# A change to a kernel

A Trainium2 kernel in Tile. Each change is traced through the code before it is run; then its result is given, and at the end why.

## The inputs

From the reference program:

~~~python
D_MODEL = 1024
BATCH = 1
SEQ = 256
DEPTH = 2
MEM_LEN = 256
HEAD_DIM = 64
DIFF_HEADS = 4
DIFF_QK = 32
DIFF_V = 2 * DIFF_QK
MLA_HEADS = 4
MLA_Q_RANK = 256
MLA_KV_RANK = 128
MLA_NOPE = 64
MLA_ROPE = 32
MLA_V = 64
SWA_Q_HEADS = 8
SWA_KV_HEADS = 2
SWA_GROUP = SWA_Q_HEADS // SWA_KV_HEADS
SWA_WINDOW = 128
D_MIX = DIFF_HEADS * DIFF_V + MLA_HEADS * MLA_V + SWA_Q_HEADS * HEAD_DIM
IN_SIZES = [DIFF_HEADS * 2 * DIFF_QK, DIFF_HEADS * 2 * DIFF_QK, DIFF_HEADS * DIFF_V,
            MLA_Q_RANK, MLA_KV_RANK, MLA_ROPE,
            SWA_Q_HEADS * HEAD_DIM, SWA_KV_HEADS * HEAD_DIM, SWA_KV_HEADS * HEAD_DIM]
D_IN = sum(IN_SIZES)
IN_SPLITS = [int(v) for v in np.cumsum(IN_SIZES)[:-1]]
X_HEADS = 4
X_HEAD_DIM = D_MODEL // X_HEADS
D_FF = -(-8 * D_MODEL // (3 * 256)) * 256
N_ALIBI = DIFF_HEADS + SWA_Q_HEADS
QBLK = 128
ROPE_THETA = 10000.0
EPS = 1e-6
CTX_LEN = 256
GRID_W = 64
N_HEADS = 16
HEAD_DIM_2 = D_MODEL // N_HEADS
D_FF_2 = 2816
N_MIXERS = 2
def setup_inputs(seed=0):
    out = dict(first_inputs(seed))
    for name, value in second_inputs(seed + 1).items():
        if name != "x":
            out[name + "_2"] = value
    return out
def setup_inputs(seed=0):
    import zlib
    import numpy as np
    out = dict(_drawn_inputs(seed))
    spreads = {}
    factors = {'g_mix_post': 2.783,
     'diff_head_g': 3.191,
     'mla_q_norm_g': 8.0,
     'mla_kv_norm_g': 8.0,
     'g_x_pre': 3.321,
     'g_x_post': 3.268,
     'g_ffn_pre': 3.0,
     'g_ffn_post': 4.174,
     'ctx_2': 200.0,
     'ada_b_2': 3.881,
     'na_rpb_2': 64.0,
     'c_ctx_2': 8.0}
    for name, (base, spread) in spreads.items():
        noise = np.random.default_rng([zlib.crc32(name.encode()), seed]).standard_normal(out[name].shape)
        drawn = base * np.exp(spread * noise) if base else spread * noise
        out[name] = jnp.asarray(drawn.astype(out[name].dtype))
    for name, factor in factors.items():
        out[name] = (out[name] * factor).astype(out[name].dtype)
    return out
~~~

## The kernel

This version passes the check below. Parts that the changes do not touch are left out, as marked.

~~~python
import math
from contextlib import ExitStack, contextmanager
import numpy as np
import concourse.bass as bass
import concourse.tile as tile
from concourse import mybir
from concourse._compat import with_exitstack
F32 = mybir.dt.float32
F32R = mybir.dt.float32r
BF16 = mybir.dt.bfloat16
I32 = mybir.dt.int32
AF = mybir.ActivationFunctionType
# ... lines 13 to 16 left out
P = 128
D = 1024
S = 256
NT = S // P
KD = D // P
DFF = 2816
DEPTH = 2
EPS = 1e-6
BIG = 1e30
ALPHA = (2.0 * DEPTH) ** 0.25
UNIT = 1024
# ... lines 28 to 34 stand in the diff
C_ID = 0
C_INV = C_ID + 128
C_DSC = C_INV + 16
# ... lines 38 to 77 left out
    return a, b
def urgent(f):
    def g(self, *args, **kw):
# ... lines 81 to 86 stand in the diff
        self.z = [[alloc([P, 4, S], name, F32R) for _ in range((nk + 3) // 4)] for _ in range(2)]
    def tok(self, k, t):
        return [z[k // 4][:, k % 4, t * P:(t + 1) * P] for z in self.z]
    def all(self, k):
        return [z[k // 4][:, k % 4] for z in self.z]
    def group(self, g, n, t):
        i, o = divmod(g, 4)
        return [z[i][:, o:o + n, t * P:(t + 1) * P] for z in self.z]
class Net:
    def __init__(self, ctx, tc, a):
# ... lines 97 to 99 left out
        self.pw = pool("w", bufs=NW)
        self.pwh = pool("wh", bufs=NH)
        self.pr = pool("r", bufs=NR)
        self.pf = pool("f", bufs=NF)
        self.pt = pool("gt", bufs=NP)
# ... lines 105 to 108 left out
        self.pc = pool("c", bufs=1)
# ... lines 110 to 112 left out
        self.ca = self.pc.tile([P, C_A], F32, name="ca")
        self.id = self.pc.tile([P, P], F32, name="id")
        self.one = self.pc.tile([P, P], F32, name="one")
        nc.gpsimd.memset(self.one, 1.0)
        self.pw5 = self.pc.tile([P, 4], F32, name="pw5")
        nc.gpsimd.memset(self.pw5, -0.5)
        self.x = [self.pc.tile([P, D], F32, name=f"x{t}") for t in range(NT)]
        self.tasks = []
# ... lines 121 to 126 stand in the diff
        self.ftag = tag
        for _ in range(n):
            if self.tasks:
                f = self.tasks.pop(0)[1]
                f()
                if f.__name__ == "load":
                    self.tasks.pop(0)[1]()
    def flush(self, key, tag="ps"):
        while any(t[0] == key for t in self.tasks):
            self.fill(1, tag)
    def slip(self, n=1):
# ... lines 138 to 143 stand in the diff
    @contextmanager
    def in_order(self):
        ins = self.nc.cur_bb.bb.instructions
        n = len(ins)
        yield
        last = {}
# ... lines 150 to 166 stand in the diff
    def r(self, shape=(P, D), name="r", dt=F32):
        return self.pr.tile(list(shape), dt, tag="r", name=self.nm(name))
    def h(self, shape, name="h", dt=F32):
        return self.ph.tile(list(shape), dt, tag="h", name=self.nm(name))
    def f(self, shape, name="f", dt=F32):
        return self.pf.tile(list(shape), dt, tag="f", name=self.nm(name))
    def junk(self):
        return self.pj.tile([P, D], BF16, tag="junk", name=self.nm("junk"))
# ... lines 175 to 181 stand in the diff
        return self.pp[tag].tile([P, 512], F32, tag=tag, name=self.nm(name))
    def bcast_row(self, src, name="g"):
        t = self.pg.tile([P, D], F32, tag="g", name=self.nm(name))
# ... lines 185 to 191 stand in the diff
    def split_w(self, w, kt, ncols, gc=None, alloc=None):
# ... lines 193 to 199 stand in the diff
        if gc is None:
            self.behind(nc.scalar.copy(H[:, 0:n], w[:, 0:n]))
            self.behind(nc.vector.tensor_tensor(out=L[:, 0:n], in0=w[:, 0:n], in1=H[:, 0:n], op=ALU.subtract))
        else:
            for k in range(kt):
                sl = slice(k * ncols, (k + 1) * ncols)
                g = self.gcol[:, gc + k:gc + k + 1]
                nc.scalar.activation(out=H[:, sl], in_=w[:, sl], func=AF.Copy, scale=g)
                nc.vector.scalar_tensor_tensor(out=L[:, sl], in0=w[:, sl], scalar=g, in1=H[:, sl], op0=ALU.mult,
                                               op1=ALU.subtract)
        return [z[:, 0:n].rearrange("p (k f) -> p k f", k=kt) for z in (H, L)]
    def unit(self, src, kt, ncols, gc=None, alloc=None):
        return self.split_w(self.load_w(src, kt, ncols), kt, ncols, gc, alloc)
    def mm3(self, out, lhs, rhs, start, stop):
        nc = self.nc
        nc.tensor.matmul(out, lhsT=lhs[0], rhs=rhs[0], start=start, stop=False)
        nc.tensor.matmul(out, lhsT=lhs[0], rhs=rhs[1], start=False, stop=False)
        nc.tensor.matmul(out, lhsT=lhs[1], rhs=rhs[0], start=False, stop=stop)
# ... lines 218 to 221 left out
    def to_hT(self, src, hT, t, mod=None, halves=(0, 1)):
        nc = self.nc
        for g in [4 * c for c in halves]:
            b = self.ps("tr", "pa")
            for k in range(4):
                nc.tensor.transpose(b[:, k * P:(k + 1) * P], src[:, (g + k) * P:(g + k + 1) * P], self.id)
            bv = b.rearrange("p (k q) -> p k q", k=4)
            if mod is not None:
                m = self.h([P, 4, P], "mod")
                for k in range(4):
                    A, B = mod[0][:, g + k:g + k + 1], mod[1][:, g + k:g + k + 1]
                    if g == 0:
                        nc.vector.tensor_scalar(out=m[:, k], in0=bv[:, k], scalar1=A, scalar2=B, op0=ALU.mult,
                                                op1=ALU.add)
                    else:
                        nc.scalar.activation(out=m[:, k], in_=bv[:, k], func=AF.Identity, scale=A, bias=B)
                bv = m
            self.hl(hT.group(g, 4, t), bv)
    def xstat(self, banks, lhs, src, c0, ncols, K, toks=(0, 1), last=0, lo=None, gc=None, nxt=None):
# ... lines 241 to 243 left out
        def part(i, g, u, cs=None):
            for k in range(g[1]):
                kk = g[0] + k
                for c in cs or range(nb):
                    cw = min(512, ncols - c * 512)
                    o = lo[i] if lo else 0
                    self.mm3(banks[i][c][:, o:o + cw], lhs(kk, toks[i]), [z[:, k, c * 512:c * 512 + cw] for z in u],
                             kk == 0, kk == K - 1)
        load = lambda g, alloc=None: self.unit(src[g[0] * P:(g[0] + g[1]) * P, c0:c0 + ncols], g[1], ncols,
                                               None if gc is None else gc + g[0], alloc)
        n = max(0, len(groups) - last)
        for g in groups[:n]:
            u = load(g)
            for i in range(len(toks)):
                part(i, g, u)
        held = [(g, load(g, self.hold(i))) for i, g in enumerate(groups[n:])]
        if nxt:
            self.nxt = nxt()
        for i in range(len(toks)):
# ... lines 263 to 270 stand in the diff
                for k0 in range(0, KD, kp)]
    def wstat(self, rhs, units, j, out):
        ks = [(k0 + k, u, k) for k0, kt, u in units for k in range(kt)]
        for i, (kk, u, k) in enumerate(ks):
            self.mm3(out, [z[:, k, j * P:(j + 1) * P] for z in u], rhs(kk), i == 0, i == len(ks) - 1)
    def rstd(self, ms, n, mult=None, add=None):
        nc = self.nc
        r = self.s(n, "rstd")
        m = self.s(n, "mse")
        if mult is not None:
            nc.gpsimd.tensor_scalar(out=m, in0=ms, scalar1=mult, scalar2=EPS, op0=ALU.mult, op1=ALU.add)
        elif add is not None:
            nc.gpsimd.tensor_scalar(out=m, in0=ms, scalar1=add, scalar2=EPS, op0=ALU.add, op1=ALU.add)
        else:
            nc.gpsimd.tensor_scalar(out=m, in0=ms, scalar1=EPS, scalar2=None, op0=ALU.add)
# ... lines 286 to 296 stand in the diff
        return self.rstd(ms, NT)
    def row_of(self, cols, r=None):
        nc = self.nc
        b = self.ps("row", "pa")
        for t in range(NT):
            d = self.h([P, P], "diag")
            nc.vector.tensor_scalar(out=d, in0=self.id, scalar1=cols[:, t:t + 1], scalar2=None, op0=ALU.mult)
# ... lines 304 to 308 left out
    def rms_post(self, banks, g):
        nc = self.nc
        for t in range(NT):
            ms = self.s(2, "ms")
            for c in range(2):
                sl = slice(c * 512, (c + 1) * 512)
                nc.scalar.activation(out=self.junk()[:, sl], in_=banks[t][c], func=AF.Square,
                                     scale=1.0 / 32, accum_out=ms[:, c:c + 1])
                nc.vector.tensor_tensor(out=banks[t][c], in0=banks[t][c], in1=g[:, sl], op=ALU.mult)
            r = self.rstd(ms[:, 0:1], 1, add=ms[:, 1:2])
            for c in range(2):
                sl = slice(c * 512, (c + 1) * 512)
                nc.vector.scalar_tensor_tensor(out=self.x[t][:, sl], in0=banks[t][c], scalar=r, in1=self.x[t][:, sl],
                                               op0=ALU.mult, op1=ALU.add)
    def proj_out(self, lhs, src, K, last=LAST, nxt=None):
        banks = [[self.ps("acc") for _ in range(2)] for _ in range(NT)]
        self.xstat(banks, lhs, src, 0, D, K, (0, 1), last, nxt=nxt)
        return banks
    def gate_unit(self, w_in, c, k0, gc=None):
        w = self.pw.tile([P, UNIT], F32, tag="w", name=self.nm("w"))
        wv = w.rearrange("p (k g f) -> p k g f", k=2, g=2)
        for i in range(2):
            self.nc.sync.dma_start(out=wv[:, :, i],
                                   in_=w_in[k0 * P:(k0 + 2) * P, i * DFF + c * 256:i * DFF + c * 256 + 256]
                                   .rearrange("(k p) f -> p k f", p=P))
        return self.split_w(w, 2, 512, None if gc is None else gc + k0)
    def gate_up(self, hT, w_in, c, rs=None, gc=None, tag="pf", first=None, mid=None):
        nc = self.nc
        bs = [self.ps("gu", tag) for _ in range(NT)]
        def part(k0, u, t):
            for k in range(2):
                self.mm3(bs[t], hT.tok(k0 + k, t), [z[:, k] for z in u], k0 + k == 0, k0 + k == KD - 1)
        if first:
            for t in range(NT):
                for i, u in enumerate(first):
                    part(2 * i, u, t)
        for k0 in range(2 * len(first or ()), KD, 2):
            u = self.gate_unit(w_in, c, k0, gc)
            for t in range(NT):
# ... lines 348 to 374 stand in the diff
            for c in cs:
                self.mm3(acc[t][c], [z[:, k % 2, t * P:(t + 1) * P] for z in gT],
                         [z[:, 0, c * 512:(c + 1) * 512] for z in u], k == 0, k == DFF // P - 1)
# ... lines 378 to 424 stand in the diff
        self.sin = self.pc.tile([P, NT, 16], F32, name="sin")
        ang = self.s(32, "ang")
        n = self.s(32, "angn")
        for t in range(NT):
            nc.vector.tensor_scalar(out=ang[:, t * 16:(t + 1) * 16], in0=self.ca[:, C_INV:C_INV + 16],
                                    scalar1=pf[:, t:t + 1], scalar2=None, op0=ALU.mult)
        magic = 12582912.0
        nc.vector.tensor_scalar(out=n, in0=ang, scalar1=1.0 / (2 * math.pi), scalar2=magic, op0=ALU.mult, op1=ALU.add)
        nc.vector.tensor_scalar(out=n, in0=n, scalar1=magic, scalar2=None, op0=ALU.subtract)
# ... lines 434 to 436 left out
        for c in (p1, p2, p3):
            nc.vector.scalar_tensor_tensor(out=ang, in0=n, scalar=-c, in1=ang, op0=ALU.mult, op1=ALU.add)
        pi = float(np.nextafter(np.float32(math.pi), np.float32(0)))
        nc.vector.tensor_scalar(out=ang, in0=ang, scalar1=pi, scalar2=-pi, op0=ALU.min, op1=ALU.max)
        nc.scalar.activation(out=self.sin.rearrange("p t f -> p (t f)"), in_=ang, func=AF.Sin)
# ... lines 442 to 448 stand in the diff
        nc.sync.dma_start(out=pr, in_=a["positions"].broadcast_to([P, S]))
        mask = self.h([P, NT, S], "swam")
        nc.sync.dma_start(out=mask, in_=a["const_b"][:, 0:512].rearrange("p (t s) -> p t s", t=NT))
        di = self.h([P, NT, S], "disti", I32)
        for t in range(NT):
            nc.gpsimd.tensor_tensor(out=di[:, t], in0=pr, in1=self.posc[:, t:t + 1].broadcast_to([P, S]), op=ALU.subtract)
        nc.scalar.activation(out=self.dist[:, 0], in_=di, func=AF.Abs)
        nc.gpsimd.tensor_tensor(out=self.dist[:, 1], in0=self.dist[:, 0], in1=mask, op=ALU.add)
    def exp_t(self, out, in_, mn, acc):
# ... lines 458 to 460 left out
        b = self.ps("tr", "pa")
# ... lines 462 to 474 left out
    def pair(self, src, dst, pr, ts=(0, 1)):
        nc = self.nc
        b = self.ps("tr", "pa")
# ... lines 478 to 481 left out
        sl = slice(ts[0] * P, (ts[-1] + 1) * P)
# ... lines 483 to 496 left out
    def l1(self, shape, name):
        return self.pl.tile(list(shape), F32, tag=name, name=self.nm(name))
    def mix(self, l):
        nc, a = self.nc, self.a
# ... lines 501 to 512 stand in the diff
        nc.sync.dma_start(out=gm[:, 384:448], in_=a["diff_head_g"][l:l + 1].broadcast_to([P, 64]))
        lp = self.h([P, 4, 32], "lp")
# ... lines 515 to 519 left out
        bv = [self.ps("val") for _ in range(NT)]
        for k0 in range(0, KD, 2):
# ... lines 522 to 558 left out
            tr = self.ps("tr", "pa")
# ... lines 560 to 591 left out
        mv = self.l1([P, NT, 256], "mv")
# ... lines 593 to 624 left out
                tr = self.ps("tr", "pa")
# ... lines 626 to 660 left out
            b = self.ps("ms", "pf")
# ... lines 662 to 762 left out
        def turn(key):
            pts = []
            for p in st[key]:
                pt = self.h([P, 512], "pt")
                self.transpose_p(p, pt)
                pts.append(pt)
            st[key] = pts
# ... lines 770 to 782 left out
        banks = self.proj_out(mT.tok, a["w_out"][l], KD)
# ... lines 784 to 818 left out
        ts = [("mem0", start)]
# ... lines 820 to 825 left out
        w_in, w_out = a["ffn_w_in_2"][0, 0], a["ffn_w_out_2"][0, 0]
        def load():
            self.craw = [self.f([P, D], "ctx") for _ in range(NT)]
            for t in range(NT):
                nc.sync.dma_start(out=self.craw[t], in_=a["ctx_2"][0, t * P:(t + 1) * P, :])
# ... lines 831 to 837 left out
        def up(c):
            self.cgT = self.gate_T(self.gate_up(self.cT, w_in, c, tag=self.ftag))
# ... lines 840 to 862 left out
        ts = [("ctx", start)]
# ... lines 864 to 868 left out
        hT = HT(self, "hT")
        rs = self.rms_pre(self.x, hT)
# ... lines 871 to 928 left out
        banks = self.proj_out(oT.tok, a["w_xo"][l], KD)
# ... lines 930 to 933 left out
        hT = HT(self, "hT")
        r = self.rms_pre(self.x, hT)
        rs = self.s(NT, "rh"), self.s(NT, "rr")
# ... lines 937 to 939 left out
        banks = self.ffn(hT, a["w_ffn_in"][l], a["w_ffn_out"][l], rs, 48 + 8 * l)
# ... lines 941 to 947 left out
        b = self.ps("tr", "pa")
# ... lines 949 to 954 left out
        b = self.ps("tr", "pa")
# ... lines 956 to 961 left out
        b = self.ps("tr", "pa")
# ... lines 963 to 971 left out
    def ada_bias(self, l):
        nc, a = self.nc, self.a
        r = self.ha([72, P], "adab")
        nc.sync.dma_start(out=r, in_=a["ada_b_2"][l].rearrange("(k p) -> k p", p=P))
        b = self.ps("tr", "pa")
        nc.tensor.transpose(b[:, 0:72], r, self.id[0:72, 0:72])
        for v in range(2):
            nc.vector.tensor_copy(self.mcol[l][:, v], b[:, 0:72])
    def ada_parts(self, l, ch):
        nc, a = self.nc, self.a
# ... lines 982 to 987 stand in the diff
            for i in range(2):
                k = 2 * u + i
                wk = w[:, i * 512:(i + 1) * 512]
                for v in vs:
                    sc = self.sc[:, k, v:v + 1]
                    if k == 0:
                        nc.vector.tensor_scalar(out=acc[v], in0=wk, scalar1=sc, scalar2=None, op0=ALU.mult)
                    else:
                        nc.vector.scalar_tensor_tensor(out=acc[v], in0=wk, scalar=sc, in1=acc[v], op0=ALU.mult,
                                                       op1=ALU.add)
            if u == 3:
                acc.append(self.par.tile([P, 32], F32, tag="adar", name=self.nm("adar")))
                for v in vs:
                    t = self.ha([P, 512], "adat")
                    nc.vector.transpose(out=t, in_=acc[v])
                    nc.vector.tensor_reduce(out=acc[-1][:, v * 16:(v + 1) * 16],
                                            in_=t.rearrange("p (b j) -> p b j", j=32), axis=AX.X, op=ALU.add)
# ... lines 1005 to 1017 left out
        b = self.ps("tr", "pa")
# ... lines 1019 to 1026 left out
    def ada_tasks(self):
        for l in range(DEPTH):
            ts = [((l, 0), lambda l=l: self.ada_bias(l))]
# ... lines 1030 to 1037 left out
    def gate(self, l, k0):
        src = self.gate_d[l][k0:k0 + 8].rearrange("k p -> (k p)").unsqueeze(0)
        return self.bcast_row(src, name="gate")
    def mod_first(self, l, v):
        A = self.s(8, "A")
        self.nc.gpsimd.tensor_scalar(out=A, in0=self.mcol[l][:, v, 8:16], scalar1=1.0, scalar2=None, op0=ALU.add)
        return A, self.mcol[l][:, v, 0:8]
    def mod_ln(self, ln_l, ln_i, l, m, v):
        nc = self.nc
        o = (ln_l * 3 + ln_i) * 8
        g, bb = self.cols[:, o:o + 8], self.cols[:, 48 + o:56 + o]
        sh, sc = self.mcol[l][:, v, m * 8:m * 8 + 8], self.mcol[l][:, v, m * 8 + 8:m * 8 + 16]
        s1, A, B = self.s(8, "s1"), self.s(8, "A"), self.s(8, "B")
        nc.gpsimd.tensor_scalar(out=s1, in0=sc, scalar1=1.0, scalar2=None, op0=ALU.add)
        nc.gpsimd.tensor_tensor(out=A, in0=s1, in1=g, op=ALU.mult)
        nc.gpsimd.tensor_tensor(out=B, in0=s1, in1=bb, op=ALU.mult)
# ... lines 1054 to 1068 stand in the diff
            z, mv = zs[t], mvs[t]
            nc.vector.tensor_scalar(out=z[:, 0:512], in0=z[:, 0:512], scalar1=mv[:, 0:1], scalar2=r, op0=ALU.subtract,
# ... lines 1071 to 1077 stand in the diff
                nc.vector.scalar_tensor_tensor(out=z[:, sl], in0=x[t][:, sl], scalar=ALPHA, in1=z[:, sl], op0=ALU.mult,
# ... lines 1079 to 1145 stand in the diff
        sm = self.s(12, "sm")
        for c in range(2):
            self.ln_z(z, sm, c, banks[c], x, gate)
        self.ln_norm(z, sm, hT, tt, mod)
        return z
    @urgent
    def ln_z(self, z, sm, c, bank, x, gate):
        nc = self.nc
        sl = slice(c * 512, (c + 1) * 512)
# ... lines 1155 to 1159 left out
    def ln_norm(self, z, sm, hT, tt, mod):
        nc = self.nc
        mv = self.s(2, "mv")
# ... lines 1163 to 1167 left out
    def na_bias_setup(self):
        nc, a = self.nc, self.a
        self.rpb_d = self.pd.tile([16, 64, 465], F32, name="rpbd")
        src = a["na_rpb_2"][0].rearrange("h y x -> h (y x)")
        nc.sync.dma_start(out=self.rpb_d, in_=src.unsqueeze(1).broadcast_to([16, 64, 465]))
        self.nb = [self.pblk.tile([P, 896], F32, name=f"nb{i}") for i in range(2)]
        for b in self.nb:
            nc.gpsimd.memset(b[:, 0:256], 0.0)
            nc.gpsimd.memset(b[:, 640:896], 0.0)
# ... lines 1177 to 1188 left out
    def na_ctx(self, hc, gq, tag="ps"):
        nc = self.nc
        W = self.a["na_w_qkv_2"][0]
# ... lines 1192 to 1211 left out
    def na(self, hc, hT, nxt):
        nc, a = self.nc, self.a
        W = a["na_w_qkv_2"][0]
# ... lines 1215 to 1262 left out
        def turn(gq, j, t):
            pts = []
            for p in state["p", gq, j, t]:
                b = self.ps("tr", "pa")
                for kk in range(4):
                    nc.tensor.transpose(b[:, kk * P:(kk + 1) * P], p[:, kk * P:(kk + 1) * P], self.id)
                pt = self.h([P, 512], "pt")
                nc.scalar.copy(pt, b)
                pts.append(pt)
            state["p", gq, j, t] = pts
# ... lines 1273 to 1290 left out
        def load(c, pr, alloc=None):
            return self.unit(WO[2 * pr * P:(2 * pr + 2) * P, c * 512:(c + 1) * 512], 2, 512, None, alloc)
# ... lines 1293 to 1314 left out
        for n, it in enumerate(items):
            if n + 1 < len(items):
# ... lines 1317 to 1322 stand in the diff
            turn(*it)
        mix(*items[-1])
        self.extra = 3
        us = [load(1, pr, self.hold(pr)) for pr in range(3)]
        us += [load(c, 3) for c in range(2)]
        self.nxt = nxt()
        for t in range(NT):
# ... lines 1330 to 1332 left out
            for c in range(2):
                product(c, 3, us[3 + c], t)
# ... lines 1335 to 1337 left out
    def conv(self, hT, nxt):
        nc, a = self.nc, self.a
        first, self.nxt = self.nxt, None
# ... lines 1341 to 1346 stand in the diff
                self.wstat(hT.all, us, 0, b[:, 0:S])
                bs.append(b)
            first = None
            u = self.hb([P, 2, S], "u")
            nc.scalar.copy(u[:, 0], bs[0][:, 0:S])
            nc.vector.tensor_tensor(out=u[:, 0], in0=u[:, 0], in1=bs[1][:, 0:S], op=ALU.mult)
            nc.vector.tensor_scalar(out=u[:, 1], in0=u[:, 0], scalar1=cw(1, k), scalar2=None, op0=ALU.mult)
            nc.vector.scalar_tensor_tensor(out=u[:, 1, 1:S], in0=u[:, 0, 0:S - 1], scalar=cw(0, k), in1=u[:, 1, 1:S],
                                           op0=ALU.mult, op1=ALU.add)
            nc.vector.scalar_tensor_tensor(out=u[:, 1, 0:S - 1], in0=u[:, 0, 1:S], scalar=cw(2, k),
                                           in1=u[:, 1, 0:S - 1], op0=ALU.mult, op1=ALU.add)
            nc.vector.tensor_tensor(out=u[:, 1], in0=u[:, 1], in1=bs[2][:, 0:S], op=ALU.mult)
            self.hl(zT.all(k), u[:, 1])
        return self.proj_out(zT.tok, a["sc_w_out_2"][0], KD, nxt=nxt)
    def block2(self, out):
        nc, a = self.nc, self.a
# ... lines 1363 to 1378 stand in the diff
            self.nk, self.nv = {}, {}
            self.nku = {0: self.wunits(W, D, 256)}
            self.nvu = {0: self.wunits(W, 2 * D, 256)}
        hT = HT(self, "h0")
        mx = self.mod_first(0, 0)
        for t in range(NT):
            self.to_hT(self.x[t], hT, t, mx)
        mod = self.mod_ln(0, 0, 0, 3, 0)
        self.extra = 1
        banks = self.ffn(hT, w_in[0, 0], w_out[0, 0], nxt=ahead(0, 0, (0, 16), na_first))
# ... lines 1389 to 1404 stand in the diff
        banks = self.ffn(hT, w_in[1, 1], w_out[1, 1], nxt=ahead(1, 2, (1, 64), lambda: None))
        update(banks, res=out)
@with_exitstack
def network(ctx: ExitStack, tc: tile.TileContext, a, out, stop=None, tap=None):
    net = Net(ctx, tc, a)
    with (tc.tile_pool(name="blk1", bufs=1) as net.pblk, tc.tile_pool(name="wa", bufs=NA) as net.pwa,
          tc.tile_pool(name="ha", bufs=4) as net.pha, tc.tile_pool(name="adar", bufs=3) as net.par,
          tc.tile_pool(name="l1", bufs=1) as net.pl, tc.tile_pool(name="g1", bufs=2) as net.pg):
        net.mem_tasks()
        net.ctx_tasks()
        for l in range(DEPTH):
            net.mix(l)
            if stop == f"mix{l}":
                return tap(net)
            net.cross(l)
            if stop == f"cross{l}":
                return tap(net)
# ... lines 1422 to 1432 stand in the diff
        "w_xkv", "w_xo", "g_ffn_pre", "g_ffn_post", "w_ffn_in", "w_ffn_out", "c_2", "ctx_2", "c_ctx_2", "ada_w_2",
        "ada_b_2", "ln_g_2", "ln_b_2", "ffn_w_in_2", "ffn_w_out_2", "na_w_qkv_2", "na_w_out_2", "na_rpb_2",
        "sc_w_in_2", "sc_conv_2", "sc_w_out_2"]
# ... lines 1436 to 1450 left out
~~~

## The check

Each version is built for the chip and then run in the instruction-level simulator with its race detector on. The run must end, and the outputs must be finite and agree with the reference within bounds. A version can fail by a data race, a semaphore race, a deadlock, NaN or inf, wrong values, a read of memory that it has not written, or a refusal by the build. The simulator fills memory that was never written with NaN and refuses most reads of bytes that still belong to an earlier tile. Tile gives a tile its slot at its first write; tiles of one tag take their slots in the order in which the code first writes them, while other ready work may be reordered; a deadlock over slots is found when the kernel is built.

## Change 1, to the kernel above

~~~diff
--- before.py
+++ after.py
@@ -28,7 +28,8 @@
 NW, NA, NH, NR, NHB, NHC, NG, NF, NP, LAST = 3, 2, 5, 10, 8, 4, 3, 6, 2, 3
 URGENT = 30
 XO = "pa"
-EVERY = 1.75
+EVERY = 3.8
+SLIP, SLIPN = 3, 4
 SLOPES = [float(np.float32(2.0 ** (-8.0 * i / 12))) for i in range(1, 13)]
 SWA_SL = SLOPES[:8]
 DIFF_SL = SLOPES[8:]
@@ -81,6 +82,7 @@
         with self.tc.high_priority(URGENT):
             return f(self, *args, **kw)
     return g
+NOSYNC = mybir.DependencyInfo(mybir.DependencyClass.NoSync, mybir.DependencyReason.DATA)
 class HT:
     def __init__(self, net, name, nk=KD, alloc=None):
         alloc = alloc or net.r
@@ -121,6 +123,9 @@
         self.later = []
         self.units = 0
         self.extra = 0
+        self.pe = None
+        self.open = False
+        self.rows = None
         self.nxt = None
         self.last = {}
     def fill(self, n=1, tag="ps"):
@@ -138,6 +143,9 @@
         for _ in range(n):
             if self.later:
                 self.later.pop(0)[1]()
+    def whole(self):
+        while self.open:
+            self.slip()
     def modulated(self, l, ch):
         while any(k <= (l, ch) for k, _ in self.later):
             self.slip()
@@ -150,17 +158,13 @@
         for i in ins[n:]:
             if i.engine in (mybir.EngineType.DVE, mybir.EngineType.Activation, mybir.EngineType.Pool):
                 if i.engine in last:
-                    self.tc.add_manual_dep(i, last[i.engine],
-                                           mybir.DependencyInfo(mybir.DependencyClass.NoSync,
-                                                                mybir.DependencyReason.DATA), reason="in order")
+                    self.tc.add_manual_dep(i, last[i.engine], NOSYNC, reason="in order")
                 last[i.engine] = i.name
         self.last = last
     def behind(self, i):
         i = i.ins
         if i.engine in self.last:
-            self.tc.add_manual_dep(i, self.last[i.engine],
-                                   mybir.DependencyInfo(mybir.DependencyClass.NoSync, mybir.DependencyReason.DATA),
-                                   reason="in order")
+            self.tc.add_manual_dep(i, self.last[i.engine], NOSYNC, reason="in order")
     def nm(self, s):
         self.n += 1
         return f"{s}_{self.n}"
@@ -175,7 +179,8 @@
     def hb(self, shape, name="hb", dt=F32):
         return self.phb.tile(list(shape), dt, tag="hb", name=self.nm(name))
     def ha(self, shape, name="ha"):
-        return self.pha.tile(list(shape), F32, tag="ha", name=self.nm(name))
+        pool, tag = (self.pe, "wh" if name == "adam" else "wl") if self.pe else (self.pha, "ha")
+        return pool.tile(list(shape), F32, tag=tag, name=self.nm(name))
     def s(self, n, name="s", dt=F32):
         return self.ps_.tile([P, n], dt, tag="s", name=self.nm(name))
     def ps(self, name="ps", tag="ps"):
@@ -185,7 +190,8 @@
         self.tc.keep_in_program_order(self.nc.sync.dma_start(out=t, in_=src.broadcast_to([P, D])))
         return t
     def load_w(self, src, kt, ncols, tag="w"):
-        w = (self.pw if tag == "w" else self.pwa).tile([P, UNIT], F32, tag=tag, name=self.nm(tag))
+        pool, tag = (self.pw, tag) if tag == "w" else (self.pz, "z") if self.pe else (self.pwa, tag)
+        w = pool.tile([P, UNIT], F32, tag=tag, name=self.nm("w"))
         v = w[:, 0:kt * ncols].rearrange("p (k f) -> p k f", k=kt)
         self.nc.sync.dma_start(out=v, in_=src.rearrange("(k p) f -> p k f", p=P))
         return w
@@ -193,7 +199,7 @@
         nc = self.nc
         n = kt * ncols
         self.units += 1
-        if int(self.units / EVERY) > int((self.units - 1) / EVERY):
+        if self.pe is None and int(self.units / EVERY) > int((self.units - 1) / EVERY):
             self.slip()
         H, L = [alloc([P, UNIT], n, F32R) if alloc else self.pwh.tile([P, UNIT], F32R, tag=n, name=self.nm(n))
                 for n in ("wh", "wl")]
@@ -263,8 +269,14 @@
             for c in range(nb):
                 for g, u in held:
                     part(i, g, u, (c,))
+    def row_loads(self):
+        if self.rows:
+            self.rows()
+            self.rows = None
     def hold(self, i):
-        return self.f if i < self.extra else None
+        return self.f if i < self.extra else self.e if self.pe and i == self.extra else None
+    def e(self, shape, name, dt):
+        return self.pe.tile(list(shape), dt, tag=name, name=self.nm(name))
     def wunits(self, src, c0, ncols, gc=None):
         kp = UNIT // ncols
         return [(k0, kp, self.unit(src[k0 * P:(k0 + kp) * P, c0:c0 + ncols], kp, ncols, None if gc is None else gc + k0))
@@ -286,11 +298,12 @@
         nc.gpsimd.tensor_tensor(out=r, in0=m, in1=self.pw5[:, 0:1].broadcast_to([P, n]), op=ALU.pow)
         return r
     def rms_pre(self, src, hT):
+        for t in range(NT):
+            self.to_hT(src[t], hT, t)
+        return self.rms_of(src)
+    def rms_of(self, src):
         nc = self.nc
         ms = self.s(NT, "ms")
-        for t in range(NT):
-            for c in range(2):
-                self.to_hT(src[t], hT, t, halves=(c,))
         for t in range(NT):
             self.tc.keep_in_program_order(nc.scalar.activation(out=self.junk(), in_=src[t], func=AF.Square,
                                                                scale=1.0 / 32, accum_out=ms[:, t:t + 1]))
@@ -348,27 +361,26 @@
                 part(k0, u, t)
             if mid and k0 == 2:
                 mid()
-        sils = []
-        for t in range(NT):
-            gate, up = bs[t][:, 0:256], bs[t][:, 256:512]
-            sil = self.hb([P, 256], "sil")
-            nc.scalar.activation(out=sil, in_=gate, func=AF.Tanh, scale=0.5 if rs is None else rs[0][:, t:t + 1])
-            nc.vector.scalar_tensor_tensor(out=sil, in0=sil, scalar=1.0, in1=gate, op0=ALU.add, op1=ALU.mult)
-            nc.vector.scalar_tensor_tensor(out=sil, in0=sil, scalar=0.5 if rs is None else rs[1][:, t:t + 1], in1=up,
-                                           op0=ALU.mult, op1=ALU.mult)
-            sils.append(sil)
-        return sils
-    def gate_T(self, sils):
-        nc = self.nc
-        gT = [self.pt.tile([P, 2, S], F32R, tag=f"gt{i}", name=self.nm("gT")) for i in range(2)]
-        for t, sil in enumerate(sils):
+        return [self.silu(bs[t], t, rs) for t in range(NT)]
+    def silu(self, b, t, rs):
+        nc = self.nc
+        gate, up = b[:, 0:256], b[:, 256:512]
+        sil = self.hb([P, 256], "sil")
+        nc.scalar.activation(out=sil, in_=gate, func=AF.Tanh, scale=0.5 if rs is None else rs[0][:, t:t + 1])
+        nc.vector.scalar_tensor_tensor(out=sil, in0=sil, scalar=1.0, in1=gate, op0=ALU.add, op1=ALU.mult)
+        nc.vector.scalar_tensor_tensor(out=sil, in0=sil, scalar=0.5 if rs is None else rs[1][:, t:t + 1], in1=up,
+                                       op0=ALU.mult, op1=ALU.mult)
+        return sil
+    def gate_T(self, sils, gT=None, ts=(0, 1)):
+        nc = self.nc
+        gT = gT or [self.pt.tile([P, 2, S], F32R, tag=f"gt{i}", name=self.nm("gT")) for i in range(2)]
+        for t in ts:
             b = self.ps("tr", "pa")
             for k in range(2):
-                nc.tensor.transpose(b[:, k * P:(k + 1) * P], sil[:, k * P:(k + 1) * P], self.id)
+                nc.tensor.transpose(b[:, k * P:(k + 1) * P], sils[t][:, k * P:(k + 1) * P], self.id)
             self.hl([z[:, :, t * P:(t + 1) * P] for z in gT], b[:, 0:256].rearrange("p (k q) -> p k q", k=2))
         return gT
-    def ffn(self, hT, w_in, w_out, rs=None, gc=None, nxt=None):
-        nc = self.nc
+    def ffn(self, hT, w_in, w_out, rs=None, gc=None, nxt=None, late=False):
         n = DFF // 256
         acc = [[self.ps("acc") for _ in range(2)] for _ in range(NT)]
         def out_part(gT, k, u, t, cs=(0, 1)):
@@ -378,47 +390,90 @@
         load = lambda k, alloc=None: self.unit(w_out[k * P:(k + 1) * P, :], 1, D, None, alloc)
         first, self.nxt = self.nxt, None
         gT = [None] * n
-        for c in range(n):
+        for c in range(n - 1):
             def transposed(c, sils):
                 gT[c] = self.gate_T(sils)
+            if c == n // 2:
+                self.row_loads()
+            if self.pe and c < n - 2:
+                self.slip(SLIP)
+            elif self.pe:
+                self.whole()
             mid = (lambda s=sils: transposed(0, s)) if c == 1 else None
             sils = self.gate_up(hT, w_in, c, rs, gc, first=first if c == 0 else None, mid=mid)
-            if 0 < c < n - 1:
+            if c > 0:
                 for k in (2 * c - 2, 2 * c - 1):
                     u = load(k)
                     for t in range(NT):
                         out_part(gT[c - 1], k, u, t)
                     if k % 2 == 0:
                         transposed(c, sils)
-        us = [load(k, self.hold(k - 2 * n + 4)) for k in range(2 * n - 4, 2 * n)]
+        bs = [self.ps("gu", "pf") for _ in range(NT)]
+        gus, us = [], []
+        def up(i, t):
+            for k in range(2):
+                self.mm3(bs[t], hT.tok(2 * i + k, t), [z[:, k] for z in gus[i]], i + k == 0, 2 * i + k == KD - 1)
+        def out(j, t, cs=(0, 1)):
+            for c in cs:
+                for k in (2 * j, 2 * j + 1):
+                    out_part(gT[n - 2 + j], 2 * n - 4 + k, us[k], t, (c,))
+        m = 2 if late else 4
+        for i in range(4):
+            gus.append(self.gate_unit(w_in, n - 1, 2 * i, gc))
+            up(i, 0)
+            if not late:
+                up(i, 1)
+        for i in range(m if late else 0):
+            up(i, 1)
+        us += [load(2 * n - 4 + k, self.hold(k)) for k in range(2)]
+        sils = [self.silu(bs[0], 0, rs)]
+        out(0, 0, (0,))
+        gT[n - 1] = self.gate_T(sils, ts=(0,))
+        out(0, 0, (1,))
+        us += [load(2 * n - 4 + k, self.hold(k)) for k in range(2, 4)]
         if nxt:
             self.nxt = nxt()
-        for t in range(NT):
-            for ks in ((0, 1), (2, 3)) if t == 0 else ((0, 1, 2, 3),):
-                if ks[0] == 2:
-                    transposed(n - 1, sils)
-                for h in range(2):
-                    for k in ks:
-                        out_part(gT[n - 2 + k // 2], 2 * n - 4 + k, us[k], t, (h,))
+        if not late:
+            sils.append(self.silu(bs[1], 1, rs))
+            self.gate_T(sils, gT[n - 1], (1,))
+            out(1, 0)
+            for c in range(2):
+                for j in range(2):
+                    out(j, 1, (c,))
+            return acc
+        out(1, 0)
+        for i in range(m, 4):
+            up(i, 1)
+        sils.append(self.silu(bs[1], 1, rs))
+        out(0, 1, (0,))
+        self.gate_T(sils, gT[n - 1], (1,))
+        out(0, 1, (1,))
+        out(1, 1)
         return acc
     def setup1(self):
         nc, a = self.nc, self.a
         load = [lambda t=t: nc.sync.dma_start(out=self.x[t], in_=a["x"][0, t * P:(t + 1) * P, :]) for t in range(NT)]
         load[0]()
         nc.scalar.dma_start(out=self.id, in_=a["const_a"][:, C_ID:C_ID + P])
+        r = self.h([16, P], "grows")
+        nc.scalar.dma_start(out=r, in_=a["g_mix_pre"].rearrange("l (k p) -> (l k) p", p=P))
         load[1]()
         self.gcol = self.pc.tile([P, 64], F32, name="gcol")
-        r = self.h([16, P], "grows")
-        nc.scalar.dma_start(out=r, in_=a["g_mix_pre"].rearrange("l (k p) -> (l k) p", p=P))
         self.posc = pc = self.s(2, "posc", I32)
         nc.scalar.dma_start(out=pc, in_=a["positions"].rearrange("o (t p) -> p (o t)", p=P))
         nc.scalar.dma_start(out=self.ca[:, P:C_A], in_=a["const_a"][:, P:C_A])
         self.dist = self.pblk.tile([P, 2, NT, S], F32, name="dist")
         hT = HT(self, "hT")
-        r1 = self.rms_pre(self.x, hT)
-        b = self.ps("tr", "pa")
-        nc.tensor.transpose(b[:, 0:16], r, self.id[0:16, 0:16])
-        nc.vector.tensor_copy(self.gcol[:, 0:16], b[:, 0:16])
+        for t in range(NT):
+            self.to_hT(self.x[t], hT, t)
+            if t == 0:
+                b = self.ps("tr")
+                self.tc.keep_in_program_order(nc.tensor.transpose(b[:, 0:16], r, self.id[0:16, 0:16]))
+                nc.vector.tensor_copy(self.gcol[:, 0:16], b[:, 0:16])
+        return hT
+    def angles(self):
+        nc = self.nc
+        pc = self.posc
         pf = self.s(2, "posf")
         nc.vector.tensor_copy(pf, pc)
         self.cos = self.pc.tile([P, NT, 16], F32, name="cos")
@@ -442,7 +497,6 @@
         nc.vector.scalar_tensor_tensor(out=n, in0=ang, scalar=-1.0, in1=ang, op0=ALU.mult, op1=ALU.max)
         nc.vector.tensor_scalar(out=n, in0=n, scalar1=-1.0, scalar2=math.pi / 2, op0=ALU.mult, op1=ALU.add)
         nc.scalar.activation(out=self.cos.rearrange("p t f -> p (t f)"), in_=n, func=AF.Sin)
-        return hT, r1
     def distances(self):
         nc, a = self.nc, self.a
         pr = self.h([P, S], "posr", I32)
@@ -501,12 +555,15 @@
         W = a["w_in"][l]
         gc = 8 * l
         if l == 0:
-            hT, r1 = self.setup1()
+            hT = self.setup1()
         else:
             hT = HT(self, "hT")
             r1 = self.rms_pre(self.x, hT)
         bm = [[self.ps("mla")] for _ in range(NT)]
         self.xstat(bm, hT.tok, W, 768, 416, KD, gc=gc)
+        if l == 0:
+            r1 = self.rms_of(self.x)
+            self.angles()
         gm = self.l1([P, 448], "gm")
         nc.sync.dma_start(out=gm[:, 0:256], in_=a["mla_q_norm_g"][l:l + 1].broadcast_to([P, 256]))
         nc.sync.dma_start(out=gm[:, 256:384], in_=a["mla_kv_norm_g"][l:l + 1].broadcast_to([P, 128]))
@@ -982,6 +1039,7 @@
         vs = (0, 1) if l == 0 and ch < 10 else (0,)
         acc = []
         def part(u):
+            self.open = u < 3
             if u == 0:
                 acc.extend(self.ha([P, 512], "adam") for _ in vs)
             w = self.load_w(a["ada_w_2"][l][u * 256:(u + 1) * 256, ch * 512:(ch + 1) * 512], 2, 512, "wa")
@@ -1054,15 +1112,17 @@
         nc.gpsimd.tensor_tensor(out=B, in0=B, in1=sh, op=ALU.add)
         return A, B
     @urgent
-    def ln_update(self, banks, x, gate, hT=None, mod=None):
+    def ln_update(self, banks, x, gate, g, bb, hT=None, mod=None, order=None, out=None):
         nc = self.nc
         zs = [self.pz.tile([P, D], F32, tag="z", name=self.nm("z")) for _ in range(NT)]
         sms = [self.s(12, "sm") for _ in range(NT)]
         mvs = [self.s(4, "mv") for _ in range(NT)]
+        half = lambda c: slice(c * 512, (c + 1) * 512)
         def stat(t):
-            mv = mvs[t]
+            mv, r = mvs[t], self.s(1, "rstd")
             nc.vector.bn_aggr(mv[:, 0:2], sms[t])
-            r = self.rstd(mv[:, 1:2], 1)
+            nc.vector.tensor_scalar(out=mv[:, 3:4], in0=mv[:, 1:2], scalar1=EPS, scalar2=None, op0=ALU.add)
+            nc.gpsimd.tensor_tensor(out=r, in0=mv[:, 3:4], in1=self.pw5[:, 0:1], op=ALU.pow)
             nc.gpsimd.tensor_scalar(out=mv[:, 2:3], in0=mv[:, 0:1], scalar1=r, scalar2=-1.0, op0=ALU.mult, op1=ALU.mult)
             return r
         def norm(t, r):
@@ -1071,7 +1131,7 @@
                                     op1=ALU.mult)
             nc.scalar.activation(out=z[:, 512:1024], in_=z[:, 512:1024], func=AF.Identity, scale=r, bias=mv[:, 2:3])
         def part(t, c, i):
-            z, sl = zs[t], slice(c * 512, (c + 1) * 512)
+            z, sl = zs[t], half(c)
             if i == 0:
                 nc.vector.tensor_tensor(out=z[:, sl], in0=banks[t][c], in1=gate[:, sl], op=ALU.mult)
             elif i == 1:
@@ -1079,67 +1139,101 @@
                                                op1=ALU.add)
             else:
                 nc.vector.bn_stats(sms[t][:, c * 6:(c + 1) * 6], z[:, sl])
-        def steps(t):
+        def turn(t):
             bs = []
-            ms = [self.h([P, 4, P], "mod") for _ in range(2)]
             for c in range(2):
-                b = self.ps("tr", "pa")
-                for k in range(4):
-                    kk = 4 * c + k
-                    nc.tensor.transpose(b[:, k * P:(k + 1) * P], zs[t][:, kk * P:(kk + 1) * P], self.id)
-                bs.append(b.rearrange("p (k q) -> p k q", k=4))
-            hs = [hT.group(4 * c, 4, t) for c in range(2)]
-            A = lambda k: mod[0][:, k:k + 1]
-            B = lambda k: mod[1][:, k:k + 1]
-            for k in range(4):
-                nc.vector.tensor_scalar(out=ms[0][:, k], in0=bs[0][:, k], scalar1=A(k), scalar2=B(k), op0=ALU.mult,
+                for i in range(2):
+                    b = self.ps("tr", "ps" if c else "pa")
+                    for k in range(2):
+                        kk = 4 * c + 2 * i + k
+                        nc.tensor.transpose(b[:, k * P:(k + 1) * P], zs[t][:, kk * P:(kk + 1) * P], self.id)
+                    bs.append(b[:, 0:2 * P].rearrange("p (k q) -> p k q", k=2))
+            return bs
+        def modulate(t, bs, c):
+            m = self.h([P, 4, P], "mod")
+            for k in range(2):
+                kk = 4 * c + k
+                A, B = [[mod[i][:, kk + j:kk + j + 1] for j in (0, 2)] for i in range(2)]
+                nc.vector.tensor_scalar(out=m[:, k], in0=bs[2 * c][:, k], scalar1=A[0], scalar2=B[0], op0=ALU.mult,
                                         op1=ALU.add)
-                nc.scalar.activation(out=ms[1][:, k], in_=bs[1][:, k], func=AF.Identity, scale=A(4 + k), bias=B(4 + k))
-                yield
-            for c in range(2):
-                nc.scalar.copy(hs[c][0], ms[c])
-            yield
-            for c in range(2):
-                nc.vector.tensor_tensor(out=hs[c][1], in0=ms[c], in1=hs[c][0], op=ALU.subtract)
-                yield
+                nc.scalar.activation(out=m[:, 2 + k], in_=bs[2 * c + 1][:, k], func=AF.Identity, scale=A[1], bias=B[1])
+            nc.scalar.copy(hT.group(4 * c, 4, t)[0], m)
+            return m
+        def rest(t, m, c, e=None):
+            H, L = hT.group(4 * c, 4, t)
+            (e or nc.vector).tensor_tensor(out=L, in0=m, in1=H, op=ALU.subtract)
         with self.in_order():
             for c in range(2):
                 for i in range(3):
                     part(0, c, i)
             r = stat(0)
             if hT is None:
-                norm(0, r)
+                def centred(t, c):
+                    nc.vector.scalar_tensor_tensor(out=zs[t][:, half(c)], in0=zs[t][:, half(c)], scalar=mvs[t][:, 0:1],
+                                                   in1=g[:, half(c)], op0=ALU.subtract, op1=ALU.mult)
+                def scaled(t, c, r):
+                    nc.vector.scalar_tensor_tensor(out=x[t][:, half(c)], in0=zs[t][:, half(c)], scalar=r,
+                                                   in1=bb[:, half(c)], op0=ALU.mult, op1=ALU.add)
+                def store(t, c, e):
+                    e.dma_start(out=out[0, t * P:(t + 1) * P, half(c)], in_=x[t][:, half(c)])
+                for i in range(3):
+                    part(1, 0, i)
+                zh, xh = [[v[0][:, half(c)] for c in range(2)] for v in (zs, x)]
                 for c in range(2):
-                    for i in range(3):
-                        part(1, c, i)
+                    nc.scalar.activation(out=zh[c], in_=zh[c], func=AF.Identity, scale=r, bias=mvs[0][:, 2:3])
+                nc.gpsimd.tensor_tensor(out=zh[0], in0=zh[0], in1=g[:, half(0)], op=ALU.mult)
+                nc.gpsimd.tensor_tensor(out=xh[0], in0=zh[0], in1=bb[:, half(0)], op=ALU.add)
+                store(0, 0, nc.sync)
+                nc.gpsimd.tensor_tensor(out=zh[1], in0=zh[1], in1=g[:, half(1)], op=ALU.mult)
+                for i in range(3):
+                    part(1, 1, i)
+                r1 = stat(1)
+                for c in range(2):
+                    centred(1, c)
+                nc.vector.tensor_tensor(out=xh[1], in0=zh[1], in1=bb[:, half(1)], op=ALU.add)
+                store(0, 1, nc.scalar)
+                for c in range(2):
+                    scaled(1, c, r1)
+                    store(1, c, nc.scalar if c else nc.sync)
+                return
+            if order != "late":
+                part(1, 0, 0)
+            norm(0, r)
+            bs = turn(0)
+            if order == "both":
+                part(1, 0, 1)
+                part(1, 0, 2)
+                for i in range(3):
+                    part(1, 1, i)
+                r = stat(1)
+                ms = [modulate(0, bs, 0)]
+                norm(1, r)
+                ms.append(modulate(0, bs, 1))
+                rest(0, ms[0], 0)
+                rest(0, ms[1], 1, nc.gpsimd)
+            else:
+                ms = [modulate(0, bs, c) for c in range(2)]
+                rest(0, ms[0], 0)
+                if order == "late":
+                    part(1, 0, 0)
+                rest(0, ms[1], 1, nc.gpsimd)
+                part(1, 0, 1)
+                part(1, 0, 2)
+                for i in range(3):
+                    part(1, 1, i)
                 norm(1, stat(1))
-                return zs
-            part(1, 0, 0)
-            norm(0, r)
-            part(1, 0, 1)
-            s = steps(0)
-            for o in ((1, 0, 2), None, None, (1, 1, 0), None, (1, 1, 1), None, (1, 1, 2), None):
-                if o:
-                    part(*o)
-                else:
-                    next(s, None)
-            r = stat(1)
-            for _ in s:
-                pass
-            norm(1, r)
-            for _ in steps(1):
-                pass
+            bs = turn(1)
+            ms = [modulate(1, bs, c) for c in range(2)]
+            for c in range(2):
+                rest(1, ms[c], c)
         return zs
-    def ln_keep(self, zs, x, g, bb, out=None):
-        nc = self.nc
-        e = nc.gpsimd if out is None else nc.vector
+    def ln_keep(self, zs, x, g, bb):
+        nc = self.nc
         for t in range(NT):
             for c in range(2):
                 sl = slice(c * 512, (c + 1) * 512)
-                self.behind(e.tensor_tensor(out=zs[t][:, sl], in0=zs[t][:, sl], in1=g[:, sl], op=ALU.mult))
-                e.tensor_tensor(out=x[t][:, sl], in0=zs[t][:, sl], in1=bb[:, sl], op=ALU.add)
-                if out is not None:
-                    nc.sync.dma_start(out=out[0, t * P:(t + 1) * P, sl], in_=x[t][:, sl])
+                self.behind(nc.gpsimd.tensor_tensor(out=zs[t][:, sl], in0=zs[t][:, sl], in1=g[:, sl], op=ALU.mult))
+                nc.gpsimd.tensor_tensor(out=x[t][:, sl], in0=zs[t][:, sl], in1=bb[:, sl], op=ALU.add)
     @urgent
     def ln_chain(self, banks, x, gate, hT, tt, mod):
         z = self.r(name="z")
@@ -1317,6 +1411,12 @@
                 scores(*items[n + 1])
             if n:
                 mix(*items[n - 1])
+            if n == 8:
+                self.row_loads()
+            if n < 14:
+                self.slip(SLIPN)
+            else:
+                self.whole()
             if n < len(slices):
                 for f in slices[n]:
                     f()
@@ -1341,6 +1441,8 @@
         zT = HT(self, "zT")
         cw = lambda w, k: self.cols[:, 96 + w * 8 + k:97 + w * 8 + k]
         for k in range(KD):
+            if k == KD // 2:
+                self.row_loads()
             bs = []
             for us in first or self.conv_units(k):
                 b = self.ps("cv")
@@ -1363,16 +1465,19 @@
         w_in, w_out = a["ffn_w_in_2"], a["ffn_w_out_2"]
         rows = []
         def ahead(l, i, gate, first):
-            def f():
+            def load():
                 rows[:] = [self.gate(*gate), self.bcast_row(a["ln_g_2"][l, i:i + 1]),
                            self.bcast_row(a["ln_b_2"][l, i:i + 1])]
-                return first()
-            return f
+                if l == i == 0:
+                    self.na_bias_setup()
+            self.rows = load
+            return first
         first = lambda l, i: lambda: [self.gate_unit(w_in[l, i], 0, k) for k in range(0, KD, 2)]
-        def update(banks, name=None, mod=None, res=None):
+        def update(banks, name=None, mod=None, order=None, res=None):
             hT = HT(self, name) if name else None
-            zs = self.ln_update(banks, self.x, rows[0], hT, mod)
-            self.ln_keep(zs, self.x, rows[1], rows[2], res)
+            zs = self.ln_update(banks, self.x, *rows, hT, mod, order, res)
+            if name:
+                self.ln_keep(zs, self.x, *rows[1:])
             return hT
         def na_first():
             W = a["na_w_qkv_2"][0]
@@ -1389,16 +1494,17 @@
         self.extra = 0
         self.na_ctx(self.hc, 0, "pf")
         self.na_val(self.hc, 0, 0, "pf")
-        hT = update(banks, "h1", mod)
+        hT = update(banks, "h1", mod, order="both")
         mod = self.mod_ln(0, 1, 0, 6, 0)
         banks = self.na(self.hc, hT, ahead(0, 1, (0, 40), first(0, 1)))
         hT = update(banks, "h2", mod)
+        self.modulated(1, 18)
         mod = self.mod_ln(0, 2, 1, 0, 0)
-        banks = self.ffn(hT, w_in[0, 1], w_out[0, 1], nxt=ahead(0, 2, (0, 64), first(1, 0)))
-        hT = update(banks, "h3", mod)
+        banks = self.ffn(hT, w_in[0, 1], w_out[0, 1], nxt=ahead(0, 2, (0, 64), first(1, 0)), late=True)
+        hT = update(banks, "h3", mod, order="late")
         mod = self.mod_ln(1, 0, 1, 3, 0)
         banks = self.ffn(hT, w_in[1, 0], w_out[1, 0], nxt=ahead(1, 0, (1, 16), lambda: self.conv_units(0)))
-        hT = update(banks, "h4", mod)
+        hT = update(banks, "h4", mod, order="both")
         mod = self.mod_ln(1, 1, 1, 6, 0)
         banks = self.conv(hT, ahead(1, 1, (1, 40), first(1, 1)))
         hT = update(banks, "h5", mod)
@@ -1422,11 +1528,11 @@
             net.ffn1(l)
             if stop == f"ffn{l}":
                 return tap(net)
-        net.modulated(1, 18)
+        net.modulated(0, 18)
         net.flush("ctx", "pf")
     with tc.tile_pool(name="blk2", bufs=1) as net.pblk, tc.tile_pool(name="nq", bufs=2) as net.pq, \
-            tc.tile_pool(name="g", bufs=NG) as net.pg, tc.tile_pool(name="z", bufs=2) as net.pz:
-        net.na_bias_setup()
+            tc.tile_pool(name="g", bufs=NG) as net.pg, tc.tile_pool(name="z", bufs=2) as net.pz, \
+            tc.tile_pool(name="e", bufs=1) as net.pe, tc.tile_pool(name="adar2", bufs=3) as net.par:
         net.block2(out)
 _INS = ["x", "mem", "positions", "g_mix_pre", "g_mix_post", "w_in", "diff_lambda", "diff_head_g", "mla_q_norm_g",
         "mla_w_q_up", "mla_kv_norm_g", "mla_w_kv_up", "swa_sinks", "w_out", "g_x_pre", "g_x_mem", "g_x_post", "w_xq",
~~~

### Trace

1. Hunks in order.
- Constants: `EVERY` goes from 1.75 to 3.8; `SLIP, SLIPN = 3, 4` and `NOSYNC` are new.
- `Net` gains `pe`, `open`, `rows` and `whole`.
- `ha` and, for the tag `wa`, `load_w` go to pool `e` (tags `wh`/`wl`, bufs 1) and to tag `z` when `self.pe` is set.
- `split_w` slips only in block 1. `row_loads`, the new `hold` and `e` arrive.
- `rms_pre` is split. The `ffn` tail is rewritten, with a `late` form.
- `setup1` is reordered and `angles` moves out of it. `ada_parts` sets `open`.
- `ln_update` has three orders and a final form. Rows load in mid phase.
- Block 1 ends with `modulated(0, 18)`. Pools `e` and `adar2` open for block 2.

2. `setup1`. Does anything read `gcol` before it is written? The rows are loaded to `r`, transposed after `to_hT` of t=0 and copied to `gcol[:, 0:16]`. `xstat(... gc=gc)` comes after `setup1` returns. The transpose uses `self.id[0:16, 0:16]`, whose DMA stands before it. `r1` is now made by `rms_of` after `xstat`, which never takes it. `angles` reads `self.posc`, stored by `self.posc = pc = ...`. The three lines left out inside it cannot be checked.

3. The `ffn` loop, n = 11, now c = 0..9. At c=1 `mid` makes gT[0]; then k=0,1 use gT[0], and `transposed(1, sils)` follows k=0. At c=9, k=16,17 use gT[8] and gT[9] is made. The tail loads k = 18..21. `out(0, ...)` takes gT[9] with k 18,19; `out(1, ...)` takes gT[10] with 20,21. All 22 contributions occur once per (t, c), and the stop flag falls on k=21, last in every branch. This includes the non-late t=1 loop with j inside c.

4. Is the last gate/up sum complete? Non-late: i=0..3 for both t. Late: `up(i,0)` for 0..3, `up(i,1)` for 0,1, then for 2,3 before `silu(bs[1])`. Start is i+k==0 and stop is 2i+k==7. The two tokens have separate [P,512] tiles, thus separate banks, so a start flag clears no other group's bits (the Trainium skill's PSUM page limits a start to the bank and quadrants it writes).

5. Slots in the tail, bufs `NH` = 5 for `wh`/`wl`. The late call has `extra` 3, or less if it is set in lines left out. The only values seen are 1 and 0 early, then 3 in `na` before this call. us[0..2] go to `f`, six tiles for `NF` = 6; us[3] goes to `e`. gus take four of five, then `nxt` writes four more. The last of these waits for gus[2], which `up(2,1)` frees. That matmul needs hT, gus and its place after `out(1,0)`, none of which needs a unit of `nxt`. No ring forms.

6. First block 2 `ffn`, `extra` = 1: us[0] in `f`, us[1] in `e`, us[2] and us[3] in `wh`/`wl`. `na_first` writes 2+2 units of four k-tiles. Together with us[2], us[3] that is six for five, yet `out(1,0)` and `out(1,1)` release both without the new units. The remaining four `f` slots stay with context tiles, as far as the printed code shows.

7. Pool `e` has one slot per tag. Can an accumulator and a held weight block each other? `adam` takes `wh` at u=0 and is last read at u=3. At c=9 `self.whole()` slips until `open` is False, before `hold` can reach `e`. In `na`, `whole` runs from n=14. In block 2 `vs` must have one entry, since two `adam` tiles on one slot would never fit. `modulated(0, 18)` finishes all l=0 work in block 1, and for l=1 `vs = (0,)`. `adat` and `adab` use `wl`, one at a time in the printed lines. Lines 1005 to 1026 may allocate more; they are not shown.

8. Can an l=1 chunk be half done when block 1 closes, its `acc` still in the released `ha` pool? Block 1 holds roughly 125 units per layer (mix 27, cross with memory 32, ffn 66) plus about 66 for the context: 316, so at most 316/3.8 = 83 slips. l=0 has 1 + 18·4 = 73 parts plus finishing tasks in lines left out, and nothing slips before `later` is filled. Block 2 offers 9·3 + 14·4 = 83 slips and then `modulated(1, 18)`, which matches a whole l=1 list. The printed lines do not prove the boundary falls cleanly, so this stays open.

9. Tag `z`, bufs 2. Ada weights [P,1024] F32 are the same size as z. zs are last read by `ln_keep` on Pool; the next loads wait for it. Its rows were loaded in the previous phase, so the wait ends. Before the next update the weights have finished readers on Vector.

10. Rows. `ahead(...)` sets `self.rows` while arguments are evaluated, before the body. `row_loads` runs at c=5, n=8 or k=4, always before `update` unpacks `*rows`. Gate (0,16) needs l=0, done. Gate (1,16) comes after `modulated(1, 18)`. `na_bias_setup` runs at c=5 of the first `ffn`, before `na_ctx` and `na`. `mod_ln(0, 2, 1, 0, 0)` now follows `modulated(1, 18)`, which closes the read of `mcol[1]`.

11. `ln_update` banks. `turn` takes two banks on `pa` and two on `ps`. Four acc tiles hold `ps`; `part(0, c, 0)` has read banks[0][0..1] before `turn(0)`, freeing two. `turn(1)` follows all reads of banks[1] and `modulate(0, ...)`. In "late", `turn(0)`'s `pa` tiles come after `gate_T` for t=1, which does not depend on them.

12. Indices: bs[2c] holds kk = 4c, 4c+1, and bs[2c+1] holds 4c+2, 4c+3. Scalars use kk+0 and kk+2, and m is written at k and 2+k. All four blocks match. `rest` on gpsimd touches only m, H and L, all in SBUF, so the rule that GpSimd cannot access PSUM is kept. "both" computes `stat(1)` from complete `bn_stats` before `norm(1, r)`.

13. Final form. Row 0: z·r − mean·r, times g, plus bb. Row 1: (z − mean)·g, then ·r + bb. Both equal the normalisation. `mv[:, 3:4]` is written before `pow`. x is overwritten only after `part(t, c, 1)` has read it, and Tile orders each store after its write. A store on the scalar queue also enters `last` through `i.engine`, which adds only a forward edge.

14. Space: `e` adds 8 KiB plus small `adar2` tiles; the total cannot be formed. `hT` old and new take 8 of 10 `r` slots, also in the late form.

15. Weighing. No certain fault was found. The riskiest access is the shared single slot of pool `e`, closed by `self.whole()` and `modulated(0, 18)`. The open residue is an l=1 chunk carried over the block boundary, or hidden `ha` tiles on `wl`; either could show as a deadlock. The forecast is a pass.

Verdict before the run: it passes the check (chance of passing: 70 in 100).

### Result

The version passed the check.

## Why change 1 passed

A near version deadlocked:

~~~text
DeadlockException: Deadlock detected!
Tile wh_2536_12607 (needed by I-12609, InstTensorCopy from kernel.py::203) is waiting for a slot of tag 'wh' of pool 'e' (bufs=1); all of that tag's slots are held by adam_2463_12242.
Tile wh_2558_12666 (needed by I-12668, InstTensorCopy from kernel.py::203) is waiting for a slot of tag 'wh' of pool 'wh' (bufs=5); all of that tag's slots are held by wh_2543_12636, wh_2546_12642, wh_2549_12648, wh_2552_12654, wh_2555_12660.
Tile w_2602_12989 (needed by I-12990, InstDMACopy from kernel.py::192) is waiting for a slot of tag 'w' of pool 'w' (bufs=3); all of that tag's slots are held by w_2535_12605, w_2557_12664, w_2599_12983.
[cut]
~~~

From that version to this one:

~~~diff
--- before.py
+++ after.py
@@ -125,4 +125,5 @@
         self.extra = 0
         self.pe = None
+        self.open = False
         self.rows = None
         self.nxt = None
@@ -143,4 +144,7 @@
             if self.later:
                 self.later.pop(0)[1]()
+    def whole(self):
+        while self.open:
+            self.slip()
     def modulated(self, l, ch):
         while any(k <= (l, ch) for k, _ in self.later):
@@ -394,4 +398,6 @@
             if self.pe and c < n - 2:
                 self.slip(SLIP)
+            elif self.pe:
+                self.whole()
             mid = (lambda s=sils: transposed(0, s)) if c == 1 else None
             sils = self.gate_up(hT, w_in, c, rs, gc, first=first if c == 0 else None, mid=mid)
@@ -1034,4 +1040,5 @@
         acc = []
         def part(u):
+            self.open = u < 3
             if u == 0:
                 acc.extend(self.ha([P, 512], "adam") for _ in vs)
@@ -1409,4 +1416,6 @@
             if n < 14:
                 self.slip(SLIPN)
+            else:
+                self.whole()
             if n < len(slices):
                 for f in slices[n]:
@@ -1460,4 +1469,6 @@
                 rows[:] = [self.gate(*gate), self.bcast_row(a["ln_g_2"][l, i:i + 1]),
                            self.bcast_row(a["ln_b_2"][l, i:i + 1])]
+                if l == i == 0:
+                    self.na_bias_setup()
             self.rows = load
             return first
@@ -1523,5 +1534,4 @@
             tc.tile_pool(name="g", bufs=NG) as net.pg, tc.tile_pool(name="z", bufs=2) as net.pz, \
             tc.tile_pool(name="e", bufs=1) as net.pe, tc.tile_pool(name="adar2", bufs=3) as net.par:
-        net.na_bias_setup()
         net.block2(out)
 _INS = ["x", "mem", "positions", "g_mix_pre", "g_mix_post", "w_in", "diff_lambda", "diff_head_g", "mla_q_norm_g",
~~~

Pool `e` has bufs=1, and its tag `wh` serves two users. `ha` puts each `adam` accumulator there, written at u=0 and last read at u=3 by `nc.vector.transpose`. `hold(i)` puts a held `ffn` unit there when `i == self.extra`. With `extra` = 1 in the first `ffn` of block 2, that unit is `us[1]`.

The loop slips 3 parts at each of c = 0..8. A chunk can therefore be half done at c = 9, and with `self.pe` set `split_w` slips nothing in the tail. `self.whole()` at c = 9 runs parts until `self.open = u < 3` becomes False. The accumulator's last reads then stand in the code before `us[1]` is first written.

The near version lacks that call. Its message names the pair: `wh_2536_12607` waits for the slot held by `adam_2463_12242`, whose freeing parts come later in the code. The five tiles holding pool `wh`, with `wh_2558_12666` waiting, fit `us[2]`, `us[3]` and the four units of `na_first`, likely in this same call.

The deciding rule comes from the code and the message: one slot, first writes in code order, and no release before the last reader. The build found the deadlock, so no program reached a chip.

The trace in hindsight. The forecast was right. Step 7 decided it: it asked whether an accumulator and a held block could share the single slot, and closed it with `self.whole()` at c = 9. Step 6's count, six tiles for five slots, matches the shape of the near version's message. Steps 7 and 8 rested partly on left-out lines: hidden `ha` tiles, the length of the l=1 list and where the block boundary falls. The pass settles for this build that neither deadlocks nor reads a stale tile; it does not show where the boundary falls. Step 14 left the space total open, and the build settles that it fits.

To carry over. When work cut into parts keeps a tile in a one-slot tag across parts, and another user later takes that tag, check that the code runs the last reading part before the other user's first write.
